# A change to a kernel

A Trainium2 kernel in raw Bass. Each change is traced through the code before it is run; then its result is given, and at the end why.

## The inputs

From the reference program:

~~~python
D_MODEL = 1024
BATCH = 1
SEQ = 1024
DEPTH = 1
DEC_BATCH = 8
DEC_SEQ = 1
PAST_LEN = 4096
PAGE_SIZE = 128
N_GROUPS = 4
W_GRP = D_MODEL // N_GROUPS
HEAD_DIM = 64
H_A = W_GRP // HEAD_DIM
H_C = W_GRP // HEAD_DIM
H_M = 4
HEAD_DIM_M = W_GRP // H_M
G_B = 4
GB_DIM = W_GRP // G_B
CHUNK = 128
QBLK = 128
C_PAIRS = ((128, 1), (512, 4), (2048, 16))
C_WIN = 2048
N_MEM = 256
N_BUCKETS = 32
MAX_DIST = 2048
CONV_W = 3
D_FF = ((8 * D_MODEL // 3 + 127) // 128) * 128
FORGET_BIAS_MEAN = 2.0
EPS = 1e-6
NEG = -1e30
PROJ_WIDTHS = (W_GRP, W_GRP, W_GRP, H_A, W_GRP, W_GRP, W_GRP, W_GRP, W_GRP, W_GRP)
D_IN = sum(PROJ_WIDTHS)
kernel_name = 'hybrid_fox_sgu_dilated_mem_decoder_step'
_drawn_inputs = setup_inputs
def setup_inputs(seed: int = 0) -> dict:
    key = jax.random.key(seed)
    ks = iter(jax.random.split(key, 40))
    def nrm(shape, scale=1.0):
        return scale * jax.random.normal(next(ks), shape, jnp.float32)
    n_pages = PAST_LEN // PAGE_SIZE
    n_used = DEC_BATCH * n_pages
    n_pool = n_used + (n_used + 3) // 4
    cw = min(C_WIN, PAST_LEN)
    page_table = jax.random.permutation(next(ks), n_pool)[:n_used].reshape(DEC_BATCH, n_pages).astype(jnp.int32)
    return {
        'x_prompt': nrm((BATCH, SEQ, D_MODEL)),
        'x_sample': nrm((DEC_BATCH, DEC_SEQ, D_MODEL)),
        'mem_prompt': nrm((BATCH, N_MEM, D_MODEL)),
        'cache_a_k': nrm((DEPTH, n_pool, PAGE_SIZE, H_A, HEAD_DIM)),
        'cache_a_v': nrm((DEPTH, n_pool, PAGE_SIZE, H_A, HEAD_DIM)),
        'cache_a_logf': jax.nn.log_sigmoid(FORGET_BIAS_MEAN + nrm((DEPTH, n_pool, PAGE_SIZE, H_A))),
        'cache_c_k': nrm((DEPTH, DEC_BATCH, cw, H_C, HEAD_DIM)),
        'cache_c_v': nrm((DEPTH, DEC_BATCH, cw, H_C, HEAD_DIM)),
        'cache_mem_k': nrm((DEPTH, DEC_BATCH, N_MEM, H_M, HEAD_DIM_M)),
        'cache_mem_v': nrm((DEPTH, DEC_BATCH, N_MEM, H_M, HEAD_DIM_M)),
        'state_ffn_conv': nrm((DEPTH, DEC_BATCH, CONV_W - 1, 2 * D_FF)),
        'page_table': page_table,
        'norm_mix': 1.0 + nrm((DEPTH, D_MODEL), 0.02),
        'w_in': nrm((DEPTH, D_MODEL, D_IN), D_MODEL ** -0.5),
        'b_forget': FORGET_BIAS_MEAN + nrm((DEPTH, H_A), 0.5),
        'qk_gain': 1.0 + nrm((DEPTH, 6, HEAD_DIM), 0.02),
        'w_spatial': nrm((DEPTH, G_B, CHUNK, CHUNK), CHUNK ** -0.5),
        'b_spatial': 1.0 + nrm((DEPTH, G_B, CHUNK), 0.1),
        'rel_bias': nrm((N_BUCKETS, H_C), 0.1),
        'norm_mem': 1.0 + nrm((DEPTH, D_MODEL), 0.02),
        'w_mem_kv': nrm((DEPTH, D_MODEL, 2 * W_GRP), D_MODEL ** -0.5),
        'norm_out': 1.0 + nrm((DEPTH, D_MODEL), 0.02),
        'w_out': nrm((DEPTH, D_MODEL, D_MODEL), D_MODEL ** -0.5),
        'norm_ffn': 1.0 + nrm((DEPTH, D_MODEL), 0.02),
        'w_up': nrm((DEPTH, D_MODEL, 2 * D_FF), D_MODEL ** -0.5),
        'conv_w': nrm((DEPTH, CONV_W, 2 * D_FF), CONV_W ** -0.5),
        'conv_b': nrm((DEPTH, 2 * D_FF), 0.02),
        'w_down': nrm((DEPTH, D_FF, D_MODEL), D_FF ** -0.5),
    }
def setup_inputs(seed=0):
    import zlib
    import numpy as np
    out = dict(_drawn_inputs(seed))
    spreads = {}
    factors = {'norm_mix': 2.825,
     'norm_mem': 2.837,
     'norm_out': 3.573,
     'norm_ffn': 2.936,
     'conv_b': 5.106}
    for name, (base, spread) in spreads.items():
        noise = np.random.default_rng([zlib.crc32(name.encode()), seed]).standard_normal(out[name].shape)
        drawn = base * np.exp(spread * noise) if base else spread * noise
        out[name] = jnp.asarray(drawn.astype(out[name].dtype))
    for name, factor in factors.items():
        out[name] = (out[name] * factor).astype(out[name].dtype)
    return out
~~~

## The kernel

This version passes the check below. Parts that the changes do not touch are left out, as marked.

~~~python
import math
import numpy as np
import concourse.bass as bass
from concourse import mybir
from concourse.alu_op_type import AluOpType as ALU
from contextlib import ExitStack
P = 128
DM, SEQ, NSAMP, NMEM = 1024, 1024, 8, 256
COLS = NSAMP + SEQ
KC = DM // P
NT = SEQ // P
WG, HD, NH = 256, 64, 4
# ... lines 13 to 15 left out
PAGES, PSZ, NPOOL = 32, 128, 320
# ... lines 17 to 20 left out
NR = 2 * SEQ - 1 + P - SEQ
# ... lines 22 to 33 left out
def host_constants():
# ... lines 35 to 55 left out
    c["grow"] = np.tile((np.arange(P) % (P // 4)).astype(np.int32)[:, None], (1, NSAMP * PAGES // 4))
    c["clm"] = np.tile(row[None], (4, 1)).astype(np.float32)
# ... lines 58 to 64 left out
CA_W = _o
PR = {}
# ... lines 67 to 69 left out
    PR[_n] = (_o, _o + _w)
    _o += _w
PR_W = _o
def build(nc, t):
# ... lines 74 to 78 left out
    with ctx:
        base = (nc.sbuf_base + 31) // 32 * 32
# ... lines 81 to 99 left out
        ca = keep("ca", [P, CA_W])
        prm_b = keep("prm_b", [P, PR_W - PR["gain"][1]])
# ... lines 102 to 105 left out
        ptab = keep("ptab", [P, NSAMP * PAGES], i32)
# ... lines 107 to 110 left out
        hhi = keep("hhi", [P, KC, COLS], f32r)
        hoff = cur[0] - KC * COLS * 4
        hlo = keep("hlo", [P, KC, COLS], f32r)
# ... lines 114 to 125 left out
        NW = 12
        whi, o = at("whi", [P, NW, 512], f32r, o); wlo, o = at("wlo", [P, NW, 512], f32r, o)
# ... lines 128 to 134 left out
        wsT, o = at("wsT", [P, NH, P], f32, o)
        crow, o = at("crow", [4 * NT, 3, P], f32r, o)
        pidx, o = at("pidx", [P, 2], i32, o)
        pidx_end = o
        lft = at("lft", [P, 2, NH, P], f32, u10_0)[0]
        lmask = at("lmask", [P, 2 * NH * P], f32, pidx_end)[0]
        lscan = at("lscan", [P, 2 * NH * P], f32, 224416)[0]
        rtab = at("rtab", [4, NR], f32, 224416)[0]
        relb = at("relb", [32, NH], f32, 224416 + 4608)[0]
# ... lines 144 to 178 left out
        coh = at("coh", [32, NR + 320], f32, bias0 + 4096 + 1024)[0]
# ... lines 180 to 188 left out
        gtab = at("gtab", [P, 2, NSAMP * PAGES // 4], i32, rstd_off + 4 * 896)[0]
# ... lines 190 to 241 left out
        ps = ctx.enter_context(nc.psum_tensor("ps", [P, 8, 512], f32))
# ... lines 243 to 251 left out
        gain = pv("gain").rearrange("p (s k) -> p s k", s=4)
# ... lines 253 to 266 left out
        def S(name):
            if name not in sems:
                sems[name] = ctx.enter_context(nc.semaphore(name))
            return sems[name]
        units = [(5, 0), (5, 1)] + [(b, tt) for b in range(5) for tt in ["S"] + list(range(NT))]
# ... lines 272 to 277 left out
        bank = {k: (6 if k[1] == "S" else (prompt_no[k] + 2 * (k[0] in (2, 3, 4))) % 4) for k in units}
        WID = [w for _, w in BLK] + [512]
        NORM = {0: (0, 8, 0), 3: (0, 8, 2), 4: (256, 4, 4), 5: (0, 4, 5)}
        COPY = {1: (0, 256), 4: (0, 256), 5: (256, 256)}
        norm_units = [k for k in units if k[0] in NORM]
        NI = {k: i for i, k in enumerate(norm_units)}
        dve_units = [k for k in units if k[0] in NORM or k[0] == 1]
        DI = {k: i for i, k in enumerate(dve_units)}
        first_kg = UI[(1, 0)]
        def wslot(q):
            return (q + 8) % NW
# ... lines 289 to 292 left out
        def xwhere(i):
            c0, w = ((516, NMEM), (0, 516), (516, 516))[i // 8]
            return slice(c0, c0 + w), w, i % 8, 1 if i < 8 else 0
# ... lines 296 to 303 left out
        POS = {5: 0, 0: 1, 1: 2, 2: 3, 3: 4, 4: 5}
        WAT = [WID[b] for b in (5, 0, 1, 2, 3, 4)]
        def prev_in_bank(k):
            same = [m for m in units[:UI[k]] if bank[m] == bank[k]]
# ... lines 308 to 315 left out
        def chunk_turns():
            turns = {u: [] for u in range(-1, NU)}
            for b in range(1, 5):
                for kc in range(KC):
                    turns[UI[(b - 1, kc if kc < 4 else 7)]].append(POS[b] * KC + kc)
# ... lines 321 to 326 left out
        for u_, (b_, t_) in enumerate(units):
# ... lines 328 to 332 left out
        for u_ in range(NU):
            acc_ += k_room[u_]
            while n_ < NKP and acc_ * NKP >= (n_ + 1) * sum(k_room.values()) * 0.999:
# ... lines 336 to 342 stand in the diff
        vrows = t["cache_a_v"].rearrange("o n (p r) h e -> (o n p) (r h e)", r=4)
        lfpool = t["cache_a_logf"].rearrange("o n p h -> (o n) (p h)")
        o_ka = t["o_ka"]; o_va = t["o_va"]; o_kc = t["o_kc"]; o_vc = t["o_vc"]; o_mk = t["o_mk"]; o_mv = t["o_mv"]
        def load_pages(sp, pool, seq, group, slot, pages=range(4), dst=ring, sem="ring_ld"):
            for j in pages:
                page = sp.value_load(ptab[0:1, bass.ds(seq * PAGES + (group * 4 + j), 1)], min_val=0, max_val=NPOOL - 1)
                sp.dma_start(dst[32 * j:32 * j + 32, slot, :, :].rearrange("p r c -> p (r c)"),
                             pool[bass.ds(page, 1)].rearrange("o (p r) c -> p (o r c)", r=4))\
                    .then_inc(S(f"{sem}{slot}"), 16)
        def ck_rows(cache, c, b0):
            if c == 0:
                v = cache[0, b0:b0 + 4, 1920:2048]
            elif c == 1:
# ... lines 356 to 359 left out
        CROWS = [128, 96, 96]
        cm = [(DIL, c, b0) for b0 in (0, 4) for c in range(3)] + [(MEMG, c, b0) for b0 in (0, 4) for c in range(2)]
        NCM = len(cm)
        def cm_load(sp, dst, i, sem, key):
            g, c, b0 = cm[i]
            if g == DIL:
                src = ck_rows(t["cache_c_" + key], c, b0)
                n = CROWS[c]
# ... lines 368 to 420 left out
        NVA = NSAMP * PAGES // 4
# ... lines 422 to 448 left out
        GMAX = [(0, 0, 16, 7, 256), (0, 16, 32, 1, 0), (1, 0, 32, 1, 0), (2, 0, 32, 1, 0)]
# ... lines 450 to 454 left out
        def _(sp):
            sp.dma_start(prm_a[:, :], t["prm"][:, 0:PR["gain"][1]]).then_inc(S("prm_ld"), 16)
            def w_load(q):
                b, kc = divmod(q, KC)
                b -= 1
                src = t["w_in"][0, kc * P:(kc + 1) * P, BLK[b][0]:BLK[b][0] + WID[b]] if b >= 0 else \
                    t["w_mem"][0, kc * P:(kc + 1) * P, :]
                if q >= 4:
                    sp.wait_ge(S("w_split"), q - 3)
                sp.dma_start(wst[:, q % 4, 0:WID[b]], src).then_inc(S(f"stage_ld{q % 4}"), 16)
            def x_load(i):
                c, w, kc, _ = xwhere(i)
# ... lines 467 to 475 stand in the diff
                    sp.wait_ge(S("x_sq"), i - 3)
                if i == 2:
# ... lines 478 to 492 stand in the diff
                tok_load(i)
            def outputs(k):
# ... lines 495 to 524 left out
            def toe_load(dst, row, sem):
                r = row + 3 if row else 0
                src = scr_r[r:r + 1, 0:SEQ]
                sp.dma_start(dst, bass.AP(src.tensor, src.offset, [[1, P], [1, SEQ]])).then_inc(S(sem), 16)
# ... lines 529 to 534 left out
            for u, k in enumerate(units):
                b, tt = k
# ... lines 537 to 543 stand in the diff
                if k == (2, 2):
                    for s4 in range(4):
                        uses = [m for m in prompt_no if prompt_no[m] % 4 == s4 and m[0] in (0, 5)]
                        sp.wait_ge(S(f"zo_out{s4}"), 16 * sum(n_out[m[0]] for m in uses))
                    sp.wait_ge(S("lft_pe"), 10)
                    qk_load(0)
                if u >= 2 and units[u - 2][1] != "S" and units[u - 2][0] != 2:
                    outputs(units[u - 2])
                if u >= 4 and units[u - 4][1] != "S" and units[u - 4][0] == 2:
                    outputs(units[u - 4])
# ... lines 554 to 556 left out
                if k == (0, 4):
# ... lines 558 to 561 left out
                    sp.dma_start(qb[:, :, :], bass.AP(scr_qs.tensor, scr_qs[0].offset, [[0, P], [1, 8 * WG]]))\
                        .then_inc(S("qb_ld"), 16)
                if k == (4, 1):
                    sp.wait_ge(S("w_split"), 6 * KC)
# ... lines 566 to 569 left out
                if k == (4, 3):
                    sp.wait_ge(S("w_used"), 5 * KC)
                    for s4 in range(4):
                        uses = [m for m in prompt_no if prompt_no[m] % 4 == s4 and m[0] in (0, 1, 5)]
                        sp.wait_ge(S(f"zo_out{s4}"), 16 * sum(n_out[m[0]] for m in uses))
# ... lines 575 to 584 left out
            sp.wait_ge(S("z_done"), NU)
# ... lines 586 to 588 left out
            outputs(units[NU - 2])
            k_load(NKP + 3)
            outputs(units[NU - 1])
            for g in range(STEPS):
# ... lines 593 to 602 left out
                if g == 25:
                    sp.wait_ge(S("qs_dram"), 48)
                    sp.dma_start(qdil, bass.AP(scr_qs.tensor, scr_qs[1].offset, [[0, P], [WG, 8], [1, WG]])).then_inc(S("qb_ld"), 16)
# ... lines 606 to 616 left out
                if g == 33:
                    sp.wait_ge(S("k_used"), NKA)
                    sp.wait_ge(S("qb_ld"), 32)
                    sp.dma_start(qb[:, :, :], bass.AP(scr_qs.tensor, scr_qs[2].offset, [[0, P], [1, 8 * WG]])).then_inc(S("qb_ld"), 16)
# ... lines 621 to 696 left out
            sp.dma_start(rstd_bc[:, :], bass.AP(scr_rs.tensor, scr_rs.offset, [[0, P], [1, COLS]])).then_inc(S("mid_ld"), 16)
# ... lines 698 to 758 left out
            def wait(self, name, c):
                if c > self.cur.get(name, 0):
                    self.cur[name] = c
                    self.eng.wait_ge(S(name), c)
        def zview(k):
            return ps[0:rows(k), bank[k], :]
        def wait_zo_free(e, k):
            n = prompt_no[k]
            if n >= 4:
# ... lines 768 to 770 left out
                done = sum(n_out[x[0]] for x in prompt_no if prompt_no[x] % 4 == n % 4 and prompt_no[x] < n and x[0] != 2)
# ... lines 772 to 778 left out
        def ocols(buf, x):
            tt = XT[x]
            c0, r = (0, NSAMP) if tt == "S" else (NSAMP + tt * P, P)
            return buf[:, :, c0:c0 + r].rearrange("p (b k) c -> p b k c", b=2)
        OPART = (slice(0, NSAMP + 3 * P), slice(NSAMP + 3 * P, NSAMP + 6 * P), slice(NSAMP + 6 * P, COLS))
        def U3(par):
            return ps[:, 3 * par:3 * par + 3, 0:CH]
        def c3(ap):
# ... lines 787 to 805 stand in the diff
                m.then_inc(S("st_pe"), 1)
            def page_transposes():
                pe.wait_ge(S("rtab"), 4)
                pe.wait_ge(S("lfp_ld"), 32)
                for i in range(2):
                    for h in range(NH):
                        pe.transpose(ps[:, 4 + i, h * P:(h + 1) * P], lfp[:, i, h::NH], ident).then_inc(S("lft_pe"), 1)
            def page_sums():
                pe.wait_ge(S("lsuf"), 1)
                pe.wait_ge(S("lft_cp"), 2)
                for i in range(2):
                    v = slice(i * 512, (i + 1) * 512)
                    pe.matmul(ps[:, 4 + i, :], ustr, lft[:, i].rearrange("p h c -> p (h c)"), start=True, stop=False)
                    pe.matmul(ps[:, 4 + i, :], ones, lmask[:, v], start=False, stop=True).then_inc(S("lft_pe"), 1)
            def sgu(tt):
                k = (2, tt)
                if tt == 0:
                    pe.wait_ge(S("lft_cp"), 4)
                    pe.wait_ge(S("ws_mask"), 2)
# ... lines 825 to 828 left out
                for g in range(NH):
                    i = pe.matmul(ps[:, 4 + tt % 2, g * HD:(g + 1) * HD], wsT[:, g, :], v[:, g * HD:(g + 1) * HD],
# ... lines 831 to 833 left out
            def prep(H, piece):
# ... lines 835 to 842 left out
                elif H > 0:
# ... lines 844 to 851 left out
            def qk(g):
                H, s = divmod(g, NT)
                W = P * nblk(g)
                if g < 2:
                    T_.wait("act_z", UI[units[NU - 3 + g]] + 1)
                    T_.wait("dve_z", DI[units[NU - 3 + g]] + 1)
# ... lines 858 to 885 left out
                else:
                    q_ = qhl if s < 4 else q1c
                    for a in range(2):
                        q0, c = a * 512 + (s % 4) * P, a * NMEM
                        out = ps[:, bank_, c:c + NMEM]
# ... lines 891 to 897 stand in the diff
                    pe.wait_ge(S("ob_ready"), NT)
                    pe.wait_ge(S("crow"), 3)
# ... lines 900 to 902 left out
                        prep(0, piece)
                if pk is not None:
# ... lines 905 to 920 stand in the diff
                    out = ps[:, bank[k], 0:w]
# ... lines 922 to 938 stand in the diff
                    pe.wait_ge(S("lft_cp"), 4)
                    pe.matmul(ps[:, 7, 0:32], ustr, lf[:, 0:32], start=True, stop=False)
# ... lines 941 to 980 left out
            def v_sum(k):
# ... lines 982 to 987 left out
                for q in range(4):
                    if k < NVA:
                        e_, v = sA[:, k // 8, 4 * (k % 8) + q, :], vring[:, k % 4, q, :]
                    else:
                        grp, c, b0 = cm[k - NVA]
                        nk = CROWS[c] if grp == DIL else P
# ... lines 994 to 1013 left out
            for g in range(STEPS + 3):
# ... lines 1015 to 1041 left out
                if g in TURN_MAX:
                    i = TURN_MAX[g]
                    grp, a, b, bank_, c0 = GMAX[i]
                    T_.wait("pm", i + 1)
                    T_.wait("s_nm", g)
                    pe.transpose(ps[0:b - a, bank_, c0:c0 + P], small[:, grp, a:b], ident).then_inc(S("mx_pe"), 1)
                if g in SEND_MAX:
                    i = SEND_MAX[g]
                    grp, a, b, bank_, c0 = GMAX[i]
# ... lines 1051 to 1093 left out
            for d in range(2, KC - 1):
                pe.wait_ge(S("wo_split"), d + 1)
                pe.wait_ge(S("x2_add"), d - 1)
                product(d % 2, lambda kc: woh(d)[:, kc, :], lambda kc: wolo[:, d % 2, kc, :],
                        lambda kc: hhi[:, kc, :], lambda kc: hlo[:, kc, :], KC).then_inc(S("out_pe"), 1)
# ... lines 1099 to 1197 left out
        def _(act):
            def split_hi(q):
                w = WAT[q // KC]
                act.wait_ge(S(f"stage_ld{q % 4}"), 16 * (q // 4 + 1))
                if q >= NW:
                    act.wait_ge(S("w_used"), q - NW + 1)
                act.activation(whi[:, wslot(q), 0:w], wst[:, q % 4, 0:w], ACT.Copy).then_inc(S("w_hi"), 1)
            def x_hi(i):
                act.wait_ge(xsem(i), xtotal(i))
                c, w, kc, g = xwhere(i)
                if i >= 2 * KC:
                    act.wait_ge(S("w_used"), kc + 1)
                act.activation(hhi[:, kc, c], xslot(i), ACT.Copy, scale=gain[:, g, kc:kc + 1]).then_inc(S("x_hi"), 1)
            def tok_square(i):
# ... lines 1212 to 1244 stand in the diff
                    act.wait_ge(S("lft_pe"), 8 + i + 1)
                    for b4 in range(4):
                        v = ps[:, 4 + i, :].rearrange("p (h b g q) -> p b q g h", h=NH, b=4, q=4)[:, b4]
                        m = act.activation(bias_k[:, :, 8 * (4 * i + b4):8 * (4 * i + b4) + 8, :], v, ACT.Copy)
                    m.then_inc(S("lft_cp"), 1)
            def bias_part(q):
                act.wait_ge(S("lft_cp"), 4)
                for r in range(4):
                    act.dma_start(biasA[32 * q:32 * q + 32, r].rearrange("p g h -> p (g h)"),
                                  bias_k[r:P:4, q].rearrange("p g h -> p (g h)")).then_inc(S("const_ld"), 16)
            def evict(u, k):
# ... lines 1256 to 1258 left out
                if k == (0, "S"):
                    second_half()
# ... lines 1261 to 1264 left out
                act.wait_ge(S("z_done"), u + 1)
                dst = zdst(k)
                if b in COPY or b == 2:
                    if tt != "S":
                        wait_zo_free(act, k)
                    elif b == 1:
                        act.wait_ge(S("zs_norm"), 1)
                if b in COPY:
                    c0, w = COPY[b]
                    if b == 1 and tt == "S":
                        w = 260
                    m = act.activation(dst[:, c0:c0 + w], z[:, c0:c0 + w], ACT.Copy, scale=rx)
                if b == 2:
                    m = act.activation(dst[:, 0:512], z[:, :], ACT.Gelu_apprx_tanh, scale=rx)
                if b in NORM:
                    c0, nh, _g = NORM[b]
                    if NI[k] >= 2:
                        act.wait_ge(S("ss_dve"), NI[k] - 1)
                    if u == NU - 1:
                        act.activation(dst[:, c0:c0 + nh * HD], z[:, c0:c0 + nh * HD], ACT.Copy, scale=rx)
                    m = act.activation(sq[0:r, NI[k] % 2, 0:nh * HD], z[:, c0:c0 + nh * HD], ACT.Square, scale=rx)
                m.then_inc(S("act_z"), 1)
# ... lines 1287 to 1293 stand in the diff
                for n in K_ASK[u]:
                    act.wait_ge(S("k_used"), n - 3)
# ... lines 1296 to 1301 left out
                if k == (2, 4):
                    act.wait_ge(S("csum_pe"), 2)
                    act.activation(crow[:, 0, :], ps[0:32, 7, 64:64 + P], ACT.Copy).then_inc(S("crow"), 1)
                    act.activation(crow[:, 2, :], ones[0:32, :], ACT.Copy, scale=0.0).then_inc(S("crow"), 1)
            for u, k in enumerate(units[0:NU - 1]):
# ... lines 1307 to 1310 left out
            def first_hi(piece):
# ... lines 1312 to 1314 left out
                if piece[0] == "q":
                    act.activation(qhl[0:HD, 0, a:a + n], z, ACT.Copy, scale=gcol(0, 0))
                    m = act.activation(q1c[0:HD, 0, a:a + n], z, ACT.Copy, scale=gcol(0, 0))
                else:
                    act.activation(khh[HD:P, 0, a:a + n], z, ACT.Copy)
                    m = act.activation(khh[0:HD, 0, a:a + n], z, ACT.Copy)
                m.then_inc(S("p_hi"), 1)
            def tail_copy(i, piece):
                T_.wait("p_lo", PN[(0, piece)])
                act.activation(cut_tails[:, i, :], ps[0:HD, FIRST[piece], FREE - 512:512], ACT.Copy).then_inc(S("tail_cp"), 1)
            def tail_hi():
                T_.wait("tail_cp", 2)
                act.activation(khh[HD:P, 0, FREE:SEQ], cut_tails[:, 0, :], ACT.Copy)
                act.activation(khh[0:HD, 0, FREE:SEQ], cut_tails[:, 0, :], ACT.Copy)
                act.activation(qhl[0:HD, 0, FREE:SEQ], cut_tails[:, 1, :], ACT.Copy, scale=gcol(0, 0))
                act.activation(q1c[0:HD, 0, FREE:SEQ], cut_tails[:, 1, :], ACT.Copy, scale=gcol(0, 0)).then_inc(S("tail_hi"), 1)
            def hi(H, piece):
                T_.wait("p_tp", PN[(H, piece)])
                i, p = int(piece[1]), H % 2
                if not two(H):
                    for a in range(2):
                        r0 = a * HD
                        if piece[0] == "q":
                            m = act.activation((q1c if i else qhl)[0:HD, p, a * 512:(a + 1) * 512], ps[r0:r0 + HD, 3, 0:512], ACT.Copy,
                                               scale=gcol(H, r0))
                        else:
                            c, z = slice(a * NMEM, (a + 1) * NMEM), ps[r0:r0 + HD, 3, 0:NMEM]
                            act.activation(khh[HD:P, p, c], z, ACT.Copy)
                            m = act.activation(khh[0:HD, p, c], z, ACT.Copy)
# ... lines 1344 to 1346 left out
                if piece[0] == "q":
                    z = ps[r0:r0 + HD, pbank(H, piece), 0:512]
                    act.activation(qhl[0:HD, p, c], z, ACT.Copy, scale=gcol(H, r0))
                    m = act.activation(q1c[0:HD, p, c], z, ACT.Copy, scale=gcol(H, r0))
# ... lines 1351 to 1367 left out
            def eva(g):
# ... lines 1369 to 1371 left out
                act.activation(pts[:, g % 2, 0:nb, :].rearrange("p b c -> p (b c)"), ps[:, 4, 0:nb * P],
                               ACT.Copy).then_inc(S("s_eva"), 1)
            def set_copy(n, k):
                T_.wait("v_used", k + 1)
                for s4 in range(4):
                    T_.wait(f"zo_out{s4}", 16 * sum(n_out[m[0]] for m in prompt_no if prompt_no[m] % 4 == s4 and m[0] != 2))
                act.activation(mkd[:, n, :], ps[:, 7, 0:WG], ACT.Copy).then_inc(S("acc_cp"), 1)
# ... lines 1379 to 1396 left out
            def w_out_hi(d):
# ... lines 1398 to 1400 left out
                act.activation(woh(d), wost(d)[:, :, :], ACT.Copy).then_inc(S("wo_hi"), 1)
            def turn_hi(x):
                r = NSAMP if XT[x] == "S" else P
                act.wait_ge(S("ot_pe"), x + 1)
                act.activation(ocols(hhi, x), OBANK(x, r), ACT.Copy).then_inc(S("o_hi"), 1)
# ... lines 1406 to 1410 left out
            act.wait_ge(S("z_done"), NU)
# ... lines 1412 to 1482 left out
            def x_high(dst, src):
                act.activation(dst, src, ACT.Copy).then_inc(S("mv_hi"), 1)
            def w_high(p, a, b):
                act.activation(uph[p % 2][:, a:b, :], upr[p % 2][:, a:b, :], ACT.Copy).then_inc(S("st_hi"), 1)
# ... lines 1487 to 1584 left out
            def down_hi(n):
# ... lines 1586 to 1588 left out
                act.activation(dnh[n % 2][:, 0:w], dnr[n % 2][:, 0:w], ACT.Copy).then_inc(S("st_hi"), 1)
# ... lines 1590 to 1631 left out
        def _(dve):
# ... lines 1633 to 1642 left out
            dve.memset(lmask[:, ::PAGES], 0.0).then_inc(S("dve_set"), 1)
            def tables():
                for s in (0, 2, 4):
                    link(dve.tensor_scalar(gq[:, s, :], gq[:, s, :], QSCALE, None, ALU.mult))
                dve.wait_ge(S("tab_ld"), 48)
# ... lines 1648 to 1654 stand in the diff
                    m = dve.tensor_scalar(bsamp[0:n, c, :], ps[0:n, 5, 256 + NH * c:256 + NH * c + NH],
                                          cv("lm")[0:n, c:c + 1], None, ALU.add)
                m.then_inc(S("rtab"), 1)
            dve.wait_ge(S("prm_ld"), 16)
            def split_lo(q):
                dve.wait_ge(S("w_hi"), q + 1)
                w = WAT[q // KC]
                dve.tensor_tensor(wlo[:, wslot(q), 0:w], wst[:, q % 4, 0:w], whi[:, wslot(q), 0:w].bitcast(f32),
                                  ALU.subtract).then_inc(S("w_split"), 1)
            def x_lo(i):
                dve.wait_ge(S("x_hi"), i + 1)
                c, w, kc, g = xwhere(i)
# ... lines 1667 to 1685 stand in the diff
                flat = lft[:, :, :, :].rearrange("p i h c -> p (i h c)")
                link(dve.tensor_tensor_scan(lscan[:, :], lmask[:, :], flat, 0.0, ALU.mult, ALU.add))
                sc = lscan[:, :].rearrange("p (s g) -> p s g", g=PAGES)
# ... lines 1689 to 1695 stand in the diff
            multiplied = {}
            def k_mul(n):
# ... lines 1698 to 1706 left out
            def reduce_sq(k):
                c0, nh, g0 = NORM[k[0]]
# ... lines 1709 to 1714 left out
            def finish_norm(k):
                c0, nh, g0 = NORM[k[0]]
                r, i = rows(k), NI[k]
                dst = zdst(k)[:, c0:c0 + nh * HD]
# ... lines 1719 to 1721 left out
                z = zview(k)[:, c0:c0 + nh * HD].rearrange("p (h e) -> p h e", e=HD)
# ... lines 1723 to 1726 left out
                if k == units[NU - 1]:
# ... lines 1728 to 1736 left out
                if not gained:
                    dve.sem_inc(S("zo_dve"), 1)
                    return
                m.then_inc(S("zo_dve"), 1)
                if k[1] == "S":
                    dve.wait_ge(S("zo_dve"), i + 1)
                    dve.sem_inc(S("zs_norm"), 1)
# ... lines 1744 to 1783 left out
            def maxima(g, lo_, hi_):
# ... lines 1785 to 1790 left out
                dve.sem_inc(S("pm"), 1)
            def column_max(i):
                grp, a, b, bank_, c0 = GMAX[i]
                T_.wait("mx_pe", 2 * i + 1)
                link(dve.tensor_reduce(out=mx[0:b - a], in_=ps[0:b - a, bank_, c0:c0 + P], axis=AX.X, op=ALU.max))
                dve.tensor_scalar(mxb[0:b - a, :], ones[0:b - a, :], mx[0:b - a], None, ALU.mult).then_inc(S("mx"), 1)
            def max_copy(i):
                grp, a, b, bank_, c0 = GMAX[i]
                T_.wait("mx_pe", 2 * i + 2)
                dve.tensor_copy(small[:, grp, 64 + a:64 + b], ps[:, bank_, c0 + P:c0 + P + b - a]).then_inc(S("gmax"), 1)
            def subtract_a(half):
                T_.wait("gmax", half + 1)
                mb = small[:, 0, 64:96].rearrange("p (b h) -> p b h", b=8)
                for b in range(4 * half, 4 * half + 4):
                    i = dve.tensor_tensor(sA[:, b], sA[:, b], mb[:, b:b + 1, :].broadcast_to([P, PAGES, NH]), ALU.subtract)
# ... lines 1806 to 1823 left out
                                  op=ALU.add).then_inc(S("esum"), 1)
            def forget_bias(half):
# ... lines 1826 to 1832 stand in the diff
            for u, k in enumerate(units[0:NU - 2]):
                b, tt = k
                for q in CT[u]:
                    split_lo(q)
# ... lines 1837 to 1848 left out
                    finish_norm(pending)
                    pending = None
# ... lines 1851 to 1857 stand in the diff
                    reduce_sq(k)
                if b == 1:
# ... lines 1860 to 2051 left out
            def turn_lo(x):
                r = NSAMP if XT[x] == "S" else P
                dve.wait_ge(S("o_hi"), x + 1)
                dve.tensor_tensor(ocols(hlo, x), OBANK(x, r), ocols(hhi, x).bitcast(f32), ALU.subtract).then_inc(S("o_lo"), 1)
# ... lines 2056 to 2412 left out
        def _(pool):
            pool.memset(nhalf[:, :], -0.5).then_inc(S("pool_chain"), 1)
            chain = [1]
            def inverse_rms(out, src, width, done, value):
                r = src.shape[0]
                n = src.shape[1]
                pool.tensor_scalar(out, src, 1.0 / width, EPS, ALU.mult, ALU.add).then_inc(S("pool_chain"), 1)
# ... lines 2420 to 2432 stand in the diff
                if k >= 4:
                    pool.wait_ge(S("v_used"), k - 3)
                if k < NVA:
                    pool.indirect_dma_start(out=vring[:, k % 4].rearrange("p r c -> p (r c)"), out_offset=None, in_=vrows,
                                            in_offset=bass.IndirectOffsetOnAxis(ap=gtab[:, 0, k:k + 1], axis=0))\
# ... lines 2438 to 2440 left out
            for u, k in enumerate(units):
                if k == (0, "S"):
                    pool.wait_ge(S("x_sq"), 6)
                    inverse_rms(rsx[:, 0:4], ssx[:, 0:4], DM, "rs_row", 2)
# ... lines 2445 to 2450 stand in the diff
                    pool.memset(q1c[HD:HD + 2, 0, 0:FREE].bitcast(f32), 1.0).then_inc(S("q_ones"), 1)
                    pool.wait_ge(S("q_ones"), 1)
                if k == units[NU - 1]:
                    pool.wait_ge(S("rs_norm"), len(norm_units) - 1)
                    pool.wait_ge(S("z_done"), NU)
# ... lines 2456 to 2506 left out
def kernel(x_prompt, x_sample, mem_prompt, cache_a_k, cache_a_v, cache_a_logf, cache_c_k, cache_c_v,
           cache_mem_k, cache_mem_v, state_ffn_conv, page_table, norm_mix, w_in, b_forget, qk_gain,
           w_spatial, b_spatial, rel_bias, norm_mem, w_mem_kv, norm_out, w_out, norm_ffn, w_up,
# ... lines 2510 to 2520 left out
    prm = np.concatenate([
# ... lines 2522 to 2562 left out
~~~

## The check

Each version is built for the chip and then run in the instruction-level simulator with its race detector on. The run must end, and the outputs must be finite and agree with the reference within bounds. A version can fail by a data race, a semaphore race, a deadlock, NaN or inf, wrong values, a read of memory that it has not written, or a refusal by the build. The simulator fills memory that was never written with NaN and refuses most reads of bytes that still belong to an earlier tile.

## Change 1, to the kernel above

~~~diff
--- before.py
+++ after.py
@@ -336,7 +336,7 @@
                 K_AT[u_].append(n_)
                 n_ += 1
         assert n_ == NKP
-        BIAS_PART = {units[units.index((0, 5)) + 1 + q]: q for q in range(4)}
+        BIAS_PART = {units[units.index((0, 7)) + 1 + q]: q for q in range(4)}
         K_ASK = {u: [n + 4 for n in K_AT.get(u - 1, ()) if n + 4 < NKP] for u in range(NU)}
         NKA = NSAMP * PAGES // 4
         kpool = t["cache_a_k"].rearrange("o n p h e -> (o n) p (h e)")
@@ -467,9 +467,18 @@
                 if i >= 7:
                     sp.wait_ge(S("x_split"), i - 6)
                 sp.dma_start(xslot(i), t["memT"][:, kc, :] if i < 8 else t["xT"][:, kc, c]).then_inc(xsem(i), 16)
-            for kc in range(2 * KC):
+            for kc in range(KC):
                 x_load(kc)
                 w_load(kc)
+            sp.dma_start(relb[:, :], t["rel_bias"]).then_inc(S("tab_ld"), 16)
+            sp.dma_start(coh[:, :], t["coh"]).then_inc(S("tab_ld"), 16)
+            sp.dma_start(rtab[:, :], t["clm"]).then_inc(S("tab_ld"), 16)
+            for kc in range(KC, 2 * KC):
+                x_load(kc)
+                w_load(kc)
+            sp.dma_start(prm_b[:, :], t["prm"][:, PR["gain"][1]:PR_W]).then_inc(S("ca_ld"), 16)
+            sp.dma_start(ca[:, :], t["ca"]).then_inc(S("ca_ld"), 16)
+            sp.dma_start(pidx[:, :], t["pidx"]).then_inc(S("ca_ld"), 16)
             def tok_load(i):
                 src, n, _ = TOK[i]
                 if i >= 4:
@@ -478,15 +487,22 @@
                     sp.wait_ge(S("rt_pe"), 6)
                 sp.dma_start(tok[i % 4][0:n], src).then_inc(S(f"tok_ld{i % 4}"), 16)
             sp.dma_start(scr_r[0:4, :], t["cmask"]).then_inc(S("rdram"), 16)
-            for i in range(2 * KC, 3 * KC):
-                if i in (16, 19):
-                    tok_load((i - 16) // 3 * 2)
-                    tok_load((i - 16) // 3 * 2 + 1)
+            tok_load(0)
+            tok_load(1)
+            for i in range(16, 20):
                 x_load(i)
-            for i in (4, 5):
-                tok_load(i)
+            tok_load(2)
+            tok_load(3)
+            for i in range(20, 23):
+                x_load(i)
+            tok_load(4)
+            tok_load(5)
+            x_load(23)
             sp.wait_ge(S("rtab"), 3)
             sp.dma_start(scr_r[4:8, :], rtab[:, :]).then_inc(S("rdram"), 16)
+            sp.dma_start(ptab[:, :], bass.AP(t["ptab"].tensor, t["ptab"].offset, [[0, P], [1, NSAMP * PAGES]])).then_inc(S("const_ld"), 16)
+            sp.dma_start(gtab[:, 1, :], t["grow"]).then_inc(S("const_ld"), 16)
+            sp.dma_start(wsT[:, :, :], t["wsT"]).then_inc(S("const_ld"), 16)
             for q in range(2 * KC, 2 * KC + 4):
                 w_load(q)
             for i in range(6, len(TOK)):
@@ -537,7 +553,7 @@
                 for q in CT_load[u]:
                     w_load(q)
                 if k == (0, 5):
-                    sp.wait_ge(S("const_ld"), 96)
+                    sp.wait_ge(S("const_ld"), 48)
                     sp.wait_ge(S("x_split"), 3 * KC)
                     for s4 in range(4):
                         load_pages(sp, kpool, 0, s4, s4)
@@ -787,19 +803,20 @@
             return ap.rearrange("p (b c) -> p b c", b=3)
         @block.tensor
         def _(pe):
-            pe.wait_ge(S("tab_ld"), 48)
-            for j in range(3):
-                w = min(512, NR - 512 * j)
-                pe.matmul(ps[0:NH, (2, 3, 5)[j], 0:w], relb[:, :], coh[:, 512 * j:512 * j + w], start=True, stop=True)\
-                    .then_inc(S("rt_pe"), 1)
-            for c in range(3):
-                n = CROWS[c]
-                o_ = NR + sum(CROWS[:c])
-                pe.matmul(ps[0:n, 5, 256 + NH * c:256 + NH * c + NH], coh[:, o_:o_ + n], relb[:, :], start=True, stop=True)\
-                    .then_inc(S("rt_pe"), 1)
-            pe.wait_ge(S("const_ld"), 96)
+            def tables():
+                pe.wait_ge(S("tab_ld"), 48)
+                for j in range(3):
+                    w = min(512, NR - 512 * j)
+                    pe.matmul(ps[0:NH, (4, 7, 5)[j], 0:w], relb[:, :], coh[:, 512 * j:512 * j + w], start=True, stop=True)\
+                        .then_inc(S("rt_pe"), 1)
+                for c in range(3):
+                    n = CROWS[c]
+                    o_ = NR + sum(CROWS[:c])
+                    pe.matmul(ps[0:n, 5, 256 + NH * c:256 + NH * c + NH], coh[:, o_:o_ + n], relb[:, :], start=True, stop=True)\
+                        .then_inc(S("rt_pe"), 1)
             def gains():
                 pe.wait_ge(S("rtab"), 4)
+                pe.wait_ge(S("ca_ld"), 48)
                 for j in range(3):
                     for r0 in (0, HD):
                         m = pe.matmul(ps[r0:r0 + HD, 7, 300 + j:301 + j], gq[0:1, 2 * j, :], ones[0:1, 0:1], start=True, stop=True)
@@ -891,7 +908,34 @@
                         pe.matmul(out, q_[:, p, q0:q0 + P], khh[:, p, c:c + NMEM], start=True, stop=False)
                         i = pe.matmul(out, q_[0:HD + 2, p, q0:q0 + P], klc[:, p, c:c + NMEM], start=False, stop=True)
                 i.then_inc(S("s_qk"), 1)
+            def side_by_side(group):
+                b = group[0][0]
+                for kc in range(KC):
+                    pe.wait_ge(S("w_split"), POS[b] * KC + kc + 1)
+                    pe.wait_ge(S("x_split"), POS[b] * KC + kc + 1)
+                    sl = wslot(POS[b] * KC + kc)
+                    for k in group:
+                        tt = k[1]
+                        c0 = 0 if tt == "S" else (516 + tt * P if b == 5 else NSAMP + tt * P)
+                        lh, ll = hhi[:, kc, c0:c0 + P], hlo[:, kc, c0:c0 + P]
+                        out = ps[:, bank[k], 0:512]
+                        pe.matmul(out, lh, whi[:, sl, :], start=(kc == 0), stop=False)
+                        pe.matmul(out, lh, wlo[:, sl, :], start=False, stop=False)
+                        i = pe.matmul(out, ll, whi[:, sl, :], start=False, stop=(kc == KC - 1))
+                        if k == (5, 1):
+                            i.then_inc(S("w_used"), 1)
+                        elif kc == KC - 1:
+                            i.then_inc(S("z_done"), 1)
+                if b == 5:
+                    pe.wait_ge(S("w_used"), KC)
+                    pe.sem_inc(S("z_done"), 1)
+            BESIDE = [(5, 0), (5, 1), (0, "S"), (0, 0), (0, 1)]
+            side_by_side(BESIDE[0:2])
+            tables()
+            side_by_side(BESIDE[2:5])
             for u, k in enumerate(units):
+                if k in BESIDE:
+                    continue
                 b, tt = k
                 pk = prev_in_bank(k)
                 if k == units[NU - 1]:
@@ -905,16 +949,12 @@
                     pe.wait_ge(S("act_z"), UI[pk] + 1)
                     if dve_last(pk):
                         pe.wait_ge(S("dve_z"), dve_last(pk))
-                elif bank[k] in (2, 3):
-                    pe.wait_ge(S("rtab"), 4)
                 c0 = 0 if tt == "S" else (516 + tt * P if b == 5 else NSAMP + tt * P)
                 for kc in range(KC):
-                    if tt == "S" or (b == 5 and tt == 0):
+                    if tt == "S":
                         pe.wait_ge(S("w_split"), POS[b] * KC + kc + 1)
-                    if b == 0:
-                        pe.wait_ge(S("x_split"), KC + kc + 1 if tt in ("S", 0, 1, 2) else 2 * KC + kc + 1)
-                    if b == 5:
-                        pe.wait_ge(S("x_split"), kc + 1)
+                    if b == 0 and tt >= 3:
+                        pe.wait_ge(S("x_split"), 2 * KC + kc + 1)
                     sl = wslot(POS[b] * KC + kc)
                     w = WID[b]
                     lh, ll = hhi[:, kc, c0:c0 + P], hlo[:, kc, c0:c0 + P]
@@ -922,17 +962,17 @@
                     pe.matmul(out, lh, whi[:, sl, 0:w], start=(kc == 0), stop=False)
                     pe.matmul(out, lh, wlo[:, sl, 0:w], start=False, stop=False)
                     i = pe.matmul(out, ll, whi[:, sl, 0:w], start=False, stop=(kc == KC - 1))
-                    if tt == NT - 1 or (b == 5 and tt == 1):
+                    if tt == NT - 1:
                         i.then_inc(S("w_used"), 1)
                     elif kc == KC - 1:
                         i.then_inc(S("z_done"), 1)
-                if tt == NT - 1 or (b == 5 and tt == 1):
+                if tt == NT - 1:
                     pe.wait_ge(S("w_used"), (POS[b] + 1) * KC)
                     pe.sem_inc(S("z_done"), 1)
-                if k == (0, "S"):
+                if k == (0, 2):
                     gains()
                     page_transposes()
-                if k == (0, 4):
+                if k == (0, 6):
                     page_sums()
                 if k == (2, 1):
                     pe.wait_ge(S("forget"), 3)
@@ -1212,33 +1252,30 @@
                 _, n, c = TOK[i]
                 act.wait_ge(S(f"tok_ld{i % 4}"), 16 * (i // 4 + 1))
                 act.activation(tok[i % 4][0:n], tok[i % 4][0:n], ACT.Square, accum_out=ssx[0:n, c:c + 1]).then_inc(S("x_sq"), 1)
-            act.dma_start(relb[:, :], t["rel_bias"]).then_inc(S("tab_ld"), 16)
-            act.dma_start(coh[:, :], t["coh"]).then_inc(S("tab_ld"), 16)
-            act.dma_start(ca[:, :], t["ca"]).then_inc(S("const_ld"), 16)
-            act.dma_start(rtab[:, :], t["clm"]).then_inc(S("tab_ld"), 16)
-            act.dma_start(pidx[:, :], t["pidx"]).then_inc(S("const_ld"), 16)
-            act.dma_start(ptab[:, :], bass.AP(t["ptab"].tensor, t["ptab"].offset, [[0, P], [1, NSAMP * PAGES]])).then_inc(S("const_ld"), 16)
-            act.dma_start(gtab[:, 1, :], t["grow"]).then_inc(S("const_ld"), 16)
-            act.dma_start(prm_b[:, :], t["prm"][:, PR["gain"][1]:PR_W]).then_inc(S("const_ld"), 16)
-            act.dma_start(wsT[:, :, :], t["wsT"]).then_inc(S("const_ld"), 16)
             act.wait_ge(S("prm_ld"), 16)
             for kc in range(2 * KC):
                 x_hi(kc)
                 split_hi(kc)
             act.wait_ge(S("dve_set"), 1)
-            act.wait_ge(S("const_ld"), 96)
             tok_square(0)
             tok_square(1)
+            x_hi(16)
+            x_hi(17)
             def second_half():
-                for i in range(2 * KC, 3 * KC):
+                x_hi(18)
+                x_hi(19)
+                tok_square(2)
+                tok_square(3)
+                for i in (20, 21, 22):
                     x_hi(i)
-                    if i in (19, 20):
-                        act.wait_ge(S("lft_pe"), 4 * (i - 18))
-                        act.activation(lft[:, i - 19].rearrange("p h c -> p (h c)"), ps[:, 4 + i - 19, :], ACT.Copy)\
-                            .then_inc(S("lft_cp"), 1)
-                for i in range(2, 6):
-                    tok_square(i)
-                act.wait_ge(S("lsuf"), 1)
+                tok_square(4)
+                tok_square(5)
+                x_hi(23)
+            def page_copies():
+                for i in range(2):
+                    act.wait_ge(S("lft_pe"), 4 * (i + 1))
+                    act.activation(lft[:, i].rearrange("p h c -> p (h c)"), ps[:, 4 + i, :], ACT.Copy)\
+                        .then_inc(S("lft_cp"), 1)
             def bias_copies():
                 act.wait_ge(S("rdram"), 32)
                 for i in range(2):
@@ -1287,7 +1324,9 @@
                 if k in ((0, 0), (0, 1), (0, 2)):
                     for i in ((6, 7), (8, 9), (10,))[tt]:
                         tok_square(i)
-                if k == (0, 5):
+                if k == (0, 2):
+                    page_copies()
+                if k == (0, 7):
                     bias_copies()
                 if k in BIAS_PART:
                     bias_part(BIAS_PART[k])
@@ -1648,7 +1687,7 @@
                 for j in range(3):
                     w = min(512, NR - 512 * j)
                     dve.wait_ge(S("rt_pe"), (1, 2, 6)[j])
-                    dve.tensor_tensor(rtab[:, 512 * j:512 * j + w], ps[0:NH, (2, 3, 5)[j], 0:w], rtab[:, 512 * j:512 * j + w],
+                    dve.tensor_tensor(rtab[:, 512 * j:512 * j + w], ps[0:NH, (4, 7, 5)[j], 0:w], rtab[:, 512 * j:512 * j + w],
                                       ALU.add).then_inc(S("rtab"), 1)
                 for c in range(3):
                     n = CROWS[c]
@@ -1667,19 +1706,16 @@
                 dve.scalar_tensor_tensor(out=hlo[:, kc, c], in0=xslot(i), scalar=gain[:, g, kc:kc + 1],
                                          in1=hhi[:, kc, c].bitcast(f32), op0=ALU.mult, op1=ALU.subtract)\
                     .then_inc(S("x_split"), 1)
-            for kc in range(KC):
+            for kc in range(2 * KC):
                 x_lo(kc)
                 split_lo(kc)
-            dve.wait_ge(S("const_ld"), 96)
+            dve.wait_ge(S("ca_ld"), 48)
             tables()
-            for kc in range(KC, 2 * KC):
-                x_lo(kc)
-                split_lo(kc)
-            def second_half():
+            x_lo(16)
+            x_lo(17)
+            def page_scan():
                 dve.wait_ge(S("st_pe"), 1)
                 dve.tensor_copy(ssx[:, 11:14], ps[:, 7, 300:303])
-                for i in range(2 * KC, 3 * KC):
-                    x_lo(i)
                 dve.wait_ge(S("lft_cp"), 2)
                 dve.wait_ge(S("dve_set"), 5)
                 dve.wait_ge(S("rdram"), 32)
@@ -1689,7 +1725,7 @@
                 dve.tensor_tensor(lmask[:, :].rearrange("p (s g) -> p s g", g=PAGES),
                                   sc[:, :, PAGES - 1:PAGES].broadcast_to([P, 2 * NH * P // PAGES, PAGES]), sc, ALU.subtract)\
                     .then_inc(S("lsuf"), 1)
-                dve.wait_ge(S("const_ld"), 96)
+                dve.wait_ge(S("const_ld"), 48)
                 for i in range(4):
                     link(dve.tensor_scalar(gtab[32 * i:32 * i + 32, 0, :], ptab[32 * i:32 * i + 32, i::4], PSZ // 4, None, ALU.mult))
                 dve.tensor_tensor(gtab[:, 0, :], gtab[:, 0, :], gtab[:, 1, :], ALU.add).then_inc(S("g_rows"), 1)
@@ -1826,7 +1862,7 @@
                 T_.wait("k_used", 32 * (half + 1))
                 T_.wait("lft_cp", 4)
                 v = sA[:, 4 * half:4 * half + 4].rearrange("p b (g r) h -> p (b g) r h", r=4)
-                T_.wait("const_ld", 96 + 256)
+                T_.wait("const_ld", 48 + 256)
                 link(dve.tensor_tensor(v, v, biasA[:, :, 32 * half:32 * half + 32, :].rearrange("p r g h -> p g r h"), ALU.add))
             T_ = PassTargets(dve)
             pending = None
@@ -1851,7 +1887,10 @@
                 for n in grans:
                     granule(n)
                 if k == (0, "S"):
-                    second_half()
+                    for i in range(18, 3 * KC):
+                        x_lo(i)
+                if k == (0, 4):
+                    page_scan()
                 if k == (0, 3):
                     dve.wait_ge(S("rs_row"), 3)
                 if b in NORM:
@@ -2420,13 +2459,11 @@
                 chain[0] += 1
                 pool.wait_ge(S("pool_chain"), chain[0])
                 pool.tensor_tensor(out, out, nhalf[0:r, 0:n], ALU.pow).then_inc(S(done), 1)
-            pool.wait_ge(S("const_ld"), 96)
+            pool.wait_ge(S("ca_ld"), 48)
             for i in range(2):
                 pool.indirect_dma_start(out=lfp[:, i, :], out_offset=None, in_=lfpool,
                                         in_offset=bass.IndirectOffsetOnAxis(ap=pidx[:, i:i + 1], axis=0))\
                     .then_inc(S("lfp_ld"), 16)
-            pool.affine_select(out=wsT[:, :, :], in_=wsT[:, :, :], compare_op=ALU.is_ge, fill=0.0, base=0,
-                               pattern=[[0, NH], [1, P]], channel_multiplier=-1).then_inc(S("ws_mask"), 2)
             pool.wait_ge(S("x_sq"), 2)
             inverse_rms(rsx[:, 9:11], ssx[:, 9:11], DM, "rs_row", 1)
             def v_load(k):
@@ -2445,6 +2482,9 @@
                 if k == (0, 3):
                     pool.wait_ge(S("x_sq"), len(TOK))
                     inverse_rms(rsx[:, 4:9], ssx[:, 4:9], DM, "rs_row", 3)
+                    pool.wait_ge(S("const_ld"), 48)
+                    pool.affine_select(out=wsT[:, :, :], in_=wsT[:, :, :], compare_op=ALU.is_ge, fill=0.0, base=0,
+                                       pattern=[[0, NH], [1, P]], channel_multiplier=-1).then_inc(S("ws_mask"), 2)
                 if k == units[NU - 2]:
                     pool.wait_ge(S("rs_norm"), len(norm_units) - 2)
                     pool.wait_ge(S("z_done"), NU - 1)
~~~

### Trace

1. Hunks in order.
- `BIAS_PART` starts after (0,7).
- SP loads: `relb`, `coh`, `rtab` on `tab_ld`; `prm_b`, `ca`, `pidx` on new `ca_ld`; `ptab`, `gtab[:,1]`, `wsT` on `const_ld`. Token and x loads are re-interleaved.
- SP (0,5) waits `const_ld` 48.
- PE: `tables()` moves to banks 4, 7, 5; `gains` waits `ca_ld`; `side_by_side` handles five units; the wait for banks 2/3 and several split waits go; `gains`/`page_transposes` follow (0,2), `page_sums` follows (0,6).
- ACT: its DMAs and its `const_ld` wait go; `second_half` is reordered; `page_copies` at (0,2), `bias_copies` at (0,7).
- DVE: chunks 0..15 precede `tables`; x 16, 17, then 18..23 at (0,"S"); `page_scan` at (0,4); target 48+256.
- Pool: starts on `ca_ld`; `wsT` masking moves to (0,3).

2. Start-up, first trips. SP issues x 0..7 and w 0..7. `x_load(7)` needs `x_split` 1, and `w_load(4)` needs `w_split` 1. DVE needs `x_hi` 1 and `w_hi` 1, which ACT gives after `prm_ld`. Three table DMAs follow, making 48 on `tab_ld`, then x/w 8..15, then three on `ca_ld`, making 48. Last trip: `w_load(15)` needs `w_split` 12. ACT `split_hi(12)` needs `w_used` 1, which comes from (5,1) at kc 0, needing only `w_split` 1 and `x_split` 1. No cycle.

3. Can PE tables and DVE tables block each other? PE runs group 5, which needs splits 8 and 8, then `tab_ld` 48 and six matmuls, giving `rt_pe` 6. DVE reaches `tables()` after splits 16, which need `w_used` 4 at most, and then waits `rt_pe` 1, 2, 6. PE's next group needs splits 16, already given. `w_used` comes before `tables()` on PE. Closed.

4. `side_by_side` banks: prompt numbers 0..3 give (5,0)=0, (5,1)=1, (0,0)=2, (0,1)=3, and "S" is 6. Interleaved `start=(kc == 0)` therefore clears five different banks, and no group loses its bits. The tables left banks 2 and 3 for 4 and 7, so the removed `rtab` wait protects nothing there. In bank 5, the third table part is w=1151-1024=127 columns and the sample parts start at 256; each is a single start/stop matmul, so cleared bits do no harm. The fixed width 512 fits block 5 (`WID` 512) and block 0 (eight heads of 64).

5. Counts: at kc 7, (5,0) raises `z_done` to 1; (5,1) raises `w_used` to 8; PE waits 8 and then raises `z_done` to 2. Group 0 gives 3, 4, 5 in unit order. `w_used` kc+1 is attached to the last matmul of (5,1), after those of (5,0); the Trainium skill's tensor engine page states that MATMULs complete in program order, so `x_hi(16)` overwriting memory columns 516.. is ordered after both readers.

6. Removed split waits: (0,2) reads columns 264..391, inside x chunks 8..15, and PE already waited `x_split` 16 and `w_split` 16. (0,3) reads 392..519, crossing 516, and keeps 2*KC+kc+1. Later "S" units keep the `w_split` wait.

7. Token and x loads. `tok_load(2)` waits `rt_pe` 6, available by step 3. `x_load(19)` needs `x_split` 13, `x_load(22)` needs 16, and `x_load(23)` needs 17, given by `x_lo(16)` directly after DVE `tables`. `tok_load(4)` and `(5)` need `x_sq` 1 and 2, from squares placed before the units. ACT `second_half` then takes x 18, 19, tok 2, 3, x 20..22, tok 4, 5, x 23, exactly SP's order. DVE 18..23 follows `x_hi`. Pool (0,"S") waits `x_sq` 6, reachable. `tok_load(10)` needs `x_sq` 7, from the square after evict (0,0), whose inputs are loaded. No cycle appears.

8. Constants. DVE `gq` and `cv("lm")` follow `ca_ld` 48. Pool's `pidx` gathers follow it too. PE's `ident`, `ustr`, `ones` follow `gains`, which waits 48. ACT's printed reads of `ones` at (2,4) follow `csum_pe` from PE. ACT's `gain` belongs to `prm_a`, under `prm_ld`. `wsT` is masked after `const_ld` 48, and `sgu` waits `ws_mask` 2.

9. Can `bias_part` increments satisfy a `const_ld` 48 wait now that ACT no longer waits? They begin after evict (1,"S"). Evict (0,7) has NI 10 and waited `ss_dve` 9, which covers the reduction of (0,5). DVE runs `page_scan`, including `wait_ge(S("const_ld"), 48)`, at (0,4), before that reduction. So the first three DMAs always make 48 before ACT adds anything, even if SP or Pool look later. The final total is 48 + 4·4·16 = 304, the target of `forget_bias`. Closed through `ss_dve`.

10. Page chain. After (0,2), PE `gains` waits `rtab` 4, so the DVE reads of banks 4, 5, 7 are over. Transposes give `lft_pe` 8; ACT copies after 4 and 8; DVE at (0,4) waits `lft_cp` 2 and then gives `lsuf`. After (0,6), `page_sums` waits `lsuf` and `lft_cp` 2, giving `lft_pe` 10. ACT copies at (0,7), giving `lft_cp` 4, before block 2 uses bank 7 and `sgu` uses banks 4 and 5. The statistic at bank 7 columns 300:303 is copied before `lsuf`, hence before later bank 7 work. Bank conflicts are closed by these counts.

11. Overlays. `lscan` and `rtab` share 224416; the scan waits `rdram` 32, so the DMA out of `rtab` has landed. `relb` lies 4608 bytes up, beyond the 4096-byte `lscan`. `lft`, `lmask`, `lfp` and `bias_k` live longer now. `qk_load(0)` is guarded by `lft_pe` 10. Other overlays of these buffers, and the first `v_load` relative to `g_rows`, are in left-out lines.

12. `page_scan` at (0,4): does DVE hold something PE needs before (0,2) ends? (0,2) waits only on the bank 0 eviction of (5,0), and (0,6) on that of (0,2) and on the `x_split` counts that (0,3) has already waited for. Neither depends on `page_scan`. Pool at (0,3) needs `x_sq` 11 and `const_ld` 48; SP reaches those loads with only `rtab` 3 in front. It closes.

13. Forecast: no certain fault follows from the printed lines. The riskiest new access is the reuse of `const_ld` without ACT's wait, closed by `act.wait_ge(S("ss_dve"), NI[k] - 1)`. The remaining risk is an unseen overlay with the longer-lived page buffers. The version is expected to pass.

Verdict before the run: it passes the check (chance of passing: 80 in 100).

### Result

The version passed the check.

## Why change 1 passed

A near version read memory that it had not written, or went out of bounds:

~~~text
RuntimeError: Attempt to read data for sbuf tensor whi_78 (id: 35) accessed memory that's uninitialized
~~~

From that version to this one:

~~~diff
--- before.py
+++ after.py
@@ -914,5 +914,5 @@
                     pe.wait_ge(S("w_split"), POS[b] * KC + kc + 1)
                     pe.wait_ge(S("x_split"), POS[b] * KC + kc + 1)
-                    sl = (POS[b] * KC + kc) % NW
+                    sl = wslot(POS[b] * KC + kc)
                     for k in group:
                         tt = k[1]
~~~

The easiest place to break is the new `side_by_side`, which writes its own weight-slot lookup instead of using the old unit loop. The code's rule is that a reader must use the slot its writer used. `split_hi` and `split_lo` both write `whi` and `wlo` at `wslot(q)`, which is `(q + 8) % NW` with `NW = 12`. For group 5, `POS[5]` is 0, so chunks 0 to 7 lie in slots 8, 9, 10, 11, 0, 1, 2, 3. `sl = wslot(POS[b] * KC + kc)` reads exactly those, and the wait on `w_split` for `POS[b] * KC + kc + 1` covers that chunk.

The near version read slot `(POS[b] * KC + kc) % NW`. Its first trip waits for `w_split` 1, which means slot 8 is written, and then reads slot 0. Slot 0 is first written by chunk 4, which that wait does not cover. This matches the message about uninitialized `whi_78`. The semaphore count was the same in both versions; only the address differed.

The slot also has to agree for release. `split_hi(12)` overwrites slot 8 after `w_used` 1, which (5,1) raises after its last matmul on chunk 0, the chunk in slot 8. A fixed width of 512 is consistent with `WID` for group 5 and with the eight heads in `NORM[0]`.

The trace in hindsight. The forecast was right. Steps 2 to 5 carried it: the start-up chain, the five separate banks, and the `z_done` and `w_used` counts all recount correctly. One reason in step 12 is too narrow: `rtab` 3 is not the only wait in front of SP's loads. SP first also passes `rt_pe` 6 and `x_split` up to 17, and the token loads behind `x_sq` 11 follow `w_load(16)` to `w_load(19)`, which wait for `w_split` up to 16, and themselves wait for `x_sq` up to 7. Those waits are met as steps 3 and 7 show, so its conclusion holds. The trace missed one check: it counted `w_split` but never compared the slot read in `side_by_side` with the slot written by `split_hi`, which is the place where the near version failed. Step 9's count also holds: evict (0,7) has NI 10 and waits for `ss_dve` 9, the reduction of (0,5). Steps 7, 8 and 11 touched left-out lines, and step 11 left open other overlays and the first `v_load`. The pass settles those doubts for the simulator only; a chip was not run.

To carry over. When a new loop reads a rotating buffer that other engines fill, compute the slot index on both sides for the first chunk as well as the semaphore count, because a correct wait on the wrong slot protects nothing.
